# A change to a kernel

A Trainium2 kernel in raw Bass. Each change is traced through the code before it is run; then its result is given, and at the end why.

## The inputs

From the reference program:

~~~python
D_MODEL = 1024
BATCH = 1
SEQ = 128
DEPTH = 2
DEC_BATCH = 1
DEC_SEQ = 512
PAST_LEN = 128
GRID_W = 64
HEAD_DIM = 64
N_HEADS = 8
N_KV_HEADS = 2
ATTN_WIDTH = N_HEADS * HEAD_DIM
KV_WIDTH = N_KV_HEADS * HEAD_DIM
POOL_WIDTH = D_MODEL - ATTN_WIDTH
POOL_WINDOWS = (2, 4, 8, 16)
N_POOL_GROUPS = 4
POOL_GROUP_DIM = POOL_WIDTH // N_POOL_GROUPS
IN_WIDTH = ATTN_WIDTH + 2 * KV_WIDTH + POOL_WIDTH
D_FF = 2816
CONV_WIDTH = 3
Q_BLOCK = 128
ROPE_THETA = 10000.0
EPS = 1e-6
N_MOD = 6
kernel_name = 'hybrid_attn_pool_diffusion_trunk'
_drawn_inputs = setup_inputs
def setup_inputs(seed: int = 0) -> dict:
    key = jax.random.key(seed)
    ks = jax.random.split(key, 24)
    nrm = jax.random.normal
    f32 = jnp.float32
    d = D_MODEL
    return {
        'x_prompt': nrm(ks[0], (BATCH, SEQ, d), f32),
        'x_sample': nrm(ks[1], (DEC_BATCH, DEC_SEQ, d), f32),
        'cache_k': nrm(ks[2], (DEC_BATCH, DEPTH, PAST_LEN, N_KV_HEADS, HEAD_DIM), f32),
        'cache_v': nrm(ks[3], (DEC_BATCH, DEPTH, PAST_LEN, N_KV_HEADS, HEAD_DIM), f32),
        'c': nrm(ks[4], (DEC_BATCH, d), f32),
        'c_ctx': nrm(ks[5], (d,), f32),
        'w_mod': nrm(ks[6], (DEPTH, d, N_MOD * d), f32) * (0.5 * d ** -0.5),
        'b_mod': nrm(ks[7], (DEPTH, N_MOD * d), f32) * 0.01,
        'norm1_g': 1.0 + 0.05 * nrm(ks[8], (DEPTH, d), f32),
        'w_in': nrm(ks[9], (DEPTH, d, IN_WIDTH), f32) * d ** -0.5,
        'q_norm_g': 1.0 + 0.05 * nrm(ks[10], (DEPTH, HEAD_DIM), f32),
        'k_norm_g': 1.0 + 0.05 * nrm(ks[11], (DEPTH, HEAD_DIM), f32),
        'w_pool': nrm(ks[12], (DEPTH, N_POOL_GROUPS, POOL_GROUP_DIM, POOL_GROUP_DIM), f32) * POOL_GROUP_DIM ** -0.5,
        'pool_scale': 1.0 + 0.05 * nrm(ks[13], (DEPTH, POOL_WIDTH), f32),
        'w_out': nrm(ks[14], (DEPTH, d, d), f32) * d ** -0.5,
        'norm2_g': 1.0 + 0.05 * nrm(ks[15], (DEPTH, d), f32),
        'w_up': nrm(ks[16], (DEPTH, d, 2 * D_FF), f32) * d ** -0.5,
        'conv_w': nrm(ks[17], (DEPTH, CONV_WIDTH, 2 * D_FF), f32) * CONV_WIDTH ** -0.5,
        'conv_b': nrm(ks[18], (DEPTH, 2 * D_FF), f32) * 0.01,
        'w_down': nrm(ks[19], (DEPTH, D_FF, d), f32) * D_FF ** -0.5,
        'final_norm_g': 1.0 + 0.05 * nrm(ks[20], (d,), f32),
    }
def setup_inputs(seed=0):
    import zlib
    import numpy as np
    out = dict(_drawn_inputs(seed))
    spreads = {}
    factors = {'cache_k': 8.0,
     'cache_v': 6.665,
     'b_mod': 3.696,
     'q_norm_g': 8.0,
     'pool_scale': 3.926,
     'conv_b': 8.0}
    for name, (base, spread) in spreads.items():
        noise = np.random.default_rng([zlib.crc32(name.encode()), seed]).standard_normal(out[name].shape)
        drawn = base * np.exp(spread * noise) if base else spread * noise
        out[name] = __import__('jax').numpy.asarray(drawn.astype(out[name].dtype))
    for name, factor in factors.items():
        out[name] = (out[name] * factor).astype(out[name].dtype)
    return out
~~~

## The kernel

This version passes the check below. Parts that the changes do not touch are left out, as marked.

~~~python
from contextlib import ExitStack
import numpy as np
import concourse.bass as bass
from concourse import mybir
F32 = mybir.dt.float32
F32R = mybir.dt.float32r
ALU = mybir.AluOpType
ACT = mybir.ActivationFunctionType
AX_X = mybir.AxisListType.X
P = 128
HALF = P // 2
QUAD = 32
# ... lines 13 to 20 left out
    ident = np.eye(P, dtype=np.float32)
    block = np.kron(np.eye(P // head_dim), np.ones((head_dim, head_dim))).astype(np.float32)
    ones = np.ones((P, P), np.float32)
# ... lines 24 to 41 left out
def build(nc, x_prompt, x_sample, cache_k, cache_v, c, c_ctx, w_mod, b_mod, norm1_g, w_in,
          q_norm_g, k_norm_g, w_pool, pool_scale, w_out, norm2_g, w_up, conv_w, conv_b,
          w_down, final_norm_g, consts, y_prompt, y_sample, new_k, new_v):
    DEPTH, D, IN_WIDTH = w_in.shape
    TP, TS = x_prompt.shape[1], x_sample.shape[1]
    T = TP + TS
    PAST = cache_k.shape[2]
    HD = cache_k.shape[4]
# ... lines 50 to 55 left out
    NK = D // P
    NT = T // P
    NQ = AW // P
    NF = FF // P
    NG = 2
    FG = NF // NG
    N_MOD = 6
    SCALE = float(HD) ** -0.5
    assert TP == P and TS % P == 0 and KV == P and PAST == P and NF % NG == 0
    SEG = ((0, 0, TP), (1, TP, T))
    EDGE = 3 * P
    HALVES = ((0, EDGE), (EDGE, T))
    A_LO, A_HI = EDGE, T
    A_TILES, B_TILES = range(EDGE // P, NT), range(EDGE // P)
# ... lines 70 to 77 left out
    def tile_in(L):
        return L * PER_LAYER
# ... lines 80 to 83 left out
    def tile_down(L, g):
        return tile_up(L, g) + 2 * FG
# ... lines 86 to 89 left out
    with ExitStack() as ctx:
        def sb(name, shape, dt=F32, at=ctx):
            return at.enter_context(nc.sbuf_tensor(name, shape, dt))
        def sem(name):
            return ctx.enter_context(nc.semaphore(name))
        x = sb("x", [P, NK, T])
        w_raw = sb("w_raw", [P, 2, FG, P])
        w_hi = sb("w_hi", [P, 2, FG, P], F32R)
        w_lo = sb("w_lo", [P, 2, FG, P], F32R)
# ... lines 99 to 103 left out
        ident, head_ones, ones = (cst[:, i * P:(i + 1) * P] for i in range(3))
# ... lines 105 to 111 left out
        eps = sb("eps", [P, 2])
# ... lines 113 to 116 left out
        sq = sb("sq", [P, 2, T])
        ssum = sb("ssum", [P, T])
        v_feat = sb("v_feat", [P, T])
        prob = [sq[:, 0, :], sq[:, 1, :], v_feat[:, :]]
        small = sb("small", [P, 3, 4])
        rtok = sb("rtok", [P, NT])
        rq = sb("rq", [P, 2, NQ * NT * 2])
        cond_cols = ssum[:, 0:NK * QUAD].rearrange("p (k r) -> p k r", k=NK)
# ... lines 125 to 131 stand in the diff
            in_lo = sb("in_lo", [P, NK, T], F32R, at=inputs)
            with ExitStack() as own:
                xin = sb("xin", [P, NT, D], at=own)
                rows = sb("rows", [P, DEPTH, 3, P], at=own)
# ... lines 136 to 141 left out
            with ExitStack() as own:
# ... lines 143 to 150 left out
                w_third_in = [t[:, :, :].rearrange("p g t -> p (g t)")[:, 0:NK * P].rearrange("p (k n) -> p k n", k=NK)
# ... lines 152 to 164 left out
        with ExitStack() as own:
            yout = sb("yout", [P, NT, D], at=own)
            yf = sb("yf", [P, 2, T], at=own)
        pair = [ctx.enter_context(nc.psum_tensor(f"pair{i}", [P, 2 * 512], F32)) for i in range(4)]
        LIN0 = 512 - EDGE
        lin = [pair[i][:, LIN0:LIN0 + T] for i in range(4)]
        MODP = 832
        V_BMOD, V_CONVB, V_N1, V_N2, V_PS, V_QG, V_KG = (0, 0), (0, 48), (0, 92), (0, 100), (0, 108), (0, 112), (0, 113)
        V_TAP = ((1, 0), (1, NF * 2), (2, 0))
        V_FIN = (2, 44)
        N_ROWS = (114, 88, 52)
        assert 2 * NF == 44 and NK == 8
        def v(L, place, i, n=1):
            return vec[:, L, place[0], ds(place[1] + i, n)]
# ... lines 179 to 187 left out
        s_whi, s_wlo = sem("w_hi_ready"), sem("w_lo_ready")
# ... lines 189 to 194 left out
        s_sld, s_second = [sem(f"second_loaded{i}") for i in range(2)], sem("second_used")
        s_srow, s_st = sem("second_rows_copied"), sem("second_transposed")
# ... lines 197 to 203 stand in the diff
        s_nrq, s_kn, s_shuf = sem("rq_negated"), sem("key_normed"), sem("qk_shuffled")
        s_rp, s_qk = sem("rope_part"), sem("qk_ready")
# ... lines 206 to 214 left out
        s_pt, s_pte, s_o, s_ohi, s_olo = sem("prob_transposed"), sem("prob_t_ready"), sem("head_done"), sem("o_hi"), sem("o_lo")
        s_ctr, s_tap, s_silu = sem("conv_centre"), sem("conv_tap"), sem("silu_ready")
        s_act, s_ahi, s_alo = sem("act_ready"), sem("act_hi_ready"), sem("act_lo_ready")
        s_y, s_yt, s_ye, s_yn = sem("y_gained"), sem("y_transposed"), sem("y_copied"), sem("y_normed")
        s_yns = sem("y_normed_by_scalar")
# ... lines 220 to 226 left out
        def mlp_chunks(L, g):
            first = L * N_MOD + 5 + 3 * g
            return [C if C < DEPTH * N_MOD else None for C in range(first, first + 3)]
        def o_bank(pos):
            return pair[3][:, (pos % 2) * 512:(pos % 2) * 512 + NQ * P].rearrange("p (t c) -> p t c", t=NQ)
        def rq_of(sign, i):
            b, h = UNITS[i]
# ... lines 234 to 240 stand in the diff
            return E_TILE.index(n) if n in E_TILE else None
        def own_place(n):
            t = n % PER_LAYER
            if t == 2:
# ... lines 245 to 251 stand in the diff
            return upd_out(L) + (1 + g) * NK
        @block.sync
        def _(sp):
            def load_w(n, s, src, nk):
                if not isinstance(n, int) or n >= 2:
                    sp.wait_ge(s_wlo, n - 1)
                sp.dma_start(w_raw[:, s, 0:nk, :], src).then_inc(s_raw[s], 16)
# ... lines 259 to 296 left out
            for L in range(DEPTH):
# ... lines 298 to 330 left out
                for g in range(NG):
# ... lines 332 to 355 left out
                    if g + 1 < NG:
                        load_up(0, L, g + 1)
                        for s in range(2):
                            load_mod(mlp_chunks(L, g + 1)[0], s, s)
                        load_up(1, L, g + 1)
# ... lines 361 to 368 stand in the diff
        @block.gpsimd
        def _(pool):
            pool.memset(eps[:, 0:1], EPS).then_inc(s_eps, 1)
            pool.memset(eps[:, 1:2], EPS / SCALE ** 2).then_inc(s_eps, 1)
            def clear_sum(i):
                if i > 1:
                    pool.wait_ge(s_stat, i - 1)
                else:
                    pool.wait_ge(s_second, NK)
                pool.memset(ssum[:, :], 0.0).then_inc(s_ss0, 1)
            def add_squares(i, m):
                if m == 0:
                    pool.wait_ge(s_ss0, i)
                else:
                    pool.wait_ge(s_ss, adds(i - 1) + m)
                pool.wait_ge(s_sq, (i - 1) * NK + m + 1)
# ... lines 385 to 390 stand in the diff
                    pool.wait_ge(s_lin, tile_in(L))
                else:
                    pool.wait_ge(s_mfirst, NK)
                    pool.wait_ge(s_sd, 1)
                    pool.wait_ge(s_xt, NK)
                    pool.wait_ge(s_vec, DEPTH)
# ... lines 397 to 402 left out
                for g in range(NPOOL):
                    pool.wait_ge(s_u, 2 * (L * NPOOL + g + 1))
                    src, lo, hi = u[:, g, :], 0, U_W
                    for r in range(g + 1):
                        left, right = (1, 0) if r == 0 else (2 ** (r - 1), 2 ** (r - 1))
                        lo, hi = lo + left, hi - right
                        dst = tree[:, r % 2, :]
# ... lines 410 to 422 left out
                for e in range(NE):
# ... lines 424 to 428 left out
                    pool.tensor_tensor(rope[:, 1, :], rope[:, 0, :], sin, ALU.mult).then_inc(s_rp, 1)
                    pool.tensor_tensor(tgt, tgt, cos, ALU.mult).then_inc(s_rp, 1)
                    pool.wait_ge(s_rp, 2 * E + 2)
                    pool.tensor_tensor(tgt, tgt, rope[:, 1, :], ALU.add).then_inc(s_qk, 1)
# ... lines 433 to 438 stand in the diff
                        pool.wait_ge(s_silu, n + 1)
                        pool.wait_ge(s_tap, 8 * n + 8)
                        pool.tensor_tensor(silu_a[:, :], silu_a[:, :], conv[:, 1, :], ALU.mult).then_inc(s_act, 1)
# ... lines 442 to 445 left out
                                           ALU.subtract).then_inc(s_alo, 1)
# ... lines 447 to 454 stand in the diff
                act_e.wait_ge(s_raw[s], 16 * slot_loads(n, s))
                if not isinstance(n, int) or n >= 2:
                    act_e.wait_ge(s_lin, n - 1)
                act_e.activation(w_hi[:, s, 0:nk, :], w_raw[:, s, 0:nk, :], ACT.Copy).then_inc(s_whi, 1)
            def slot_loads(n, s):
                return n // 2 + 1 if isinstance(n, int) else (n - s) // 2 + 1
            def hi_own(n):
                s = n % 2
                act_e.wait_ge(s_raw[s], 16 * slot_loads(n, s))
                act_e.activation(own_place(n)[0], w_raw[:, s, 0:NK, :], ACT.Copy).then_inc(s_whi, 1)
            def hi_at(base, i, s, nk):
                act_e.wait_ge(s_raw[s], 16 * (i + (base // 2 + 1)))
                act_e.wait_ge(s_lin, 2 * i + (base + s - 1))
                act_e.activation(w_hi[:, s, 0:nk, :], w_raw[:, s, 0:nk, :], ACT.Copy).then_inc(s_whi, 1)
            def squares(i, upd, m):
                act_e.wait_ge(s_xupd, upd)
                if m >= 2:
                    act_e.wait_ge(s_ss, adds(i - 1) + m - 1)
# ... lines 473 to 481 stand in the diff
                act_e.activation(sq[:, m % 2, A_LO:A_HI], x[:, m, A_LO:A_HI], ACT.Square).then_inc(s_sqa, 1)
            def squares_b(i, upd, m):
                act_e.wait_ge(s_xupd, upd + m + 1)
                act_e.wait_ge(s_ss, adds(i - 1) + m - 1)
                act_e.activation(sq[:, m % 2, 0:EDGE], x[:, m, 0:EDGE], ACT.Square).then_inc(s_sq, 1)
            def std_a(i):
                act_e.wait_ge(s_stata, i)
                act_e.activation(rtok[:, A_TILES[0]:NT], pair[3][:, A_TILES[0]:NT], ACT.Sqrt, bias=eps[:, 0:1],
                                 scale=1.0 / D).then_inc(s_sda, 1)
            def std_b(i):
                act_e.wait_ge(s_stat, i)
                act_e.activation(rtok[:, 0:A_TILES[0]], pair[3][:, 0:A_TILES[0]], ACT.Sqrt, bias=eps[:, 0:1],
                                 scale=1.0 / D).then_inc(s_sd, 1)
            def norm(i, L, which, n, upd, early, after):
# ... lines 496 to 505 stand in the diff
                        act_e.wait_ge(s_nta, (i - 1) * NK + k + 1)
                        act_e.activation(in_hi[:, k, a:b], norm_t[:, k % 2, a:b], ACT.Identity,
                                         bias=mod[:, L, 3 * which, ci, k:k + 1]).then_inc(s_hhia, 1)
                    if k == after[0]:
                        if not early:
                            hi(n + 2, 0, NK)
# ... lines 512 to 522 stand in the diff
                        act_e.wait_ge(s_nt, 2 * (i * NK + k) + 1 + ci)
                        act_e.activation(in_hi[:, k, a:b], norm_t[:, k % 2, a:b], ACT.Identity,
                                         bias=mod[:, L, 3 * which, ci, k:k + 1]).then_inc(s_hhi, 1)
                if early:
                    act_e.wait_ge(s_raw[1], 16 * slot_loads(n + 5, 1))
                    act_e.wait_ge(s_lin, n + 2)
                    act_e.activation(w_hi[:, 1, 0:NK, :], w_raw[:, 1, 0:NK, :], ACT.Copy).then_inc(s_whi, 1)
# ... lines 530 to 569 left out
            for k in range(NK):
                act_e.wait_ge(s_xhat, k + 1)
                for ci, a, b in SEG:
                    act_e.activation(in_hi[:, k, a:b], xhat[:, k, a:b], ACT.Identity,
                                     scale=gain[:, 0, 0, ci, k:k + 1],
                                     bias=mod[:, 0, 0, ci, k:k + 1]).then_inc(s_hhi, 1)
            for L in range(DEPTH):
# ... lines 577 to 591 left out
                for n in range(N_IN):
                    N = tile_in(L) + n
# ... lines 594 to 677 left out
                for m in range(N_OUT - 2):
                    N = out + m
# ... lines 680 to 684 left out
                for g in range(NG):
                    def up_iter(j, nxt, nk, L=L, g=g):
                        n = (L * NG + g) * FG + j
                        base = tile_up(L, g)
                        for s in range(2):
# ... lines 690 to 695 left out
                            act_e.activation(conv[:, s, :], up_result(g, j, s), ACT.Identity, bias=v(L, V_CONVB, s * NF + g * FG + j),
                                             scale=v(L, V_TAP[1], s * NF + g * FG + j)).then_inc(s_ctr, 1)
# ... lines 698 to 710 left out
                    up_iter(FG - 1, tile_down(L, g), FG)
                    last = g == NG - 1 and L == DEPTH - 1
# ... lines 713 to 720 stand in the diff
                            hi(N + 2, m % 2, FG if m + 2 < NK else NK)
                        if g == NG - 1:
                            squares(2 * L + 2, upd_down(L, g) + m + 1, m)
                            if L == DEPTH - 1:
                                if m >= 2:
# ... lines 726 to 740 stand in the diff
                dve.wait_ge(s_yt, m + 1)
                dve.tensor_copy(yout[:, :, m * P:(m + 1) * P],
                                y_place(m).rearrange("p (t c) -> p t c", t=NT)).then_inc(s_ye, 1)
            def o_low(L, pos):
                b = BLOCKS[pos]
                dve.wait_ge(s_ohi, L * NT + pos + 1)
                dve.tensor_tensor(in_lo[:, 0:NQ, b * P:(b + 1) * P], o_bank(pos),
                                  in_hi[:, 0:NQ, b * P:(b + 1) * P].bitcast(F32), ALU.subtract).then_inc(s_olo, 1)
# ... lines 749 to 756 left out
            def mod_unit(C, k, s, conds=(0, 1)):
                if C is None:
                    return
                half = k // 2 if isinstance(k, int) else (k - s) // 2
# ... lines 761 to 785 left out
            def mod_finish(C):
# ... lines 787 to 797 left out
                else:
                    dve.wait_ge(s_mred, C - 3)
                    for r in range(P // QUAD):
                        rows_ = slice(r * QUAD, (r + 1) * QUAD)
                        sums = pair[2][rows_, MODP:MODP + 2 * D // QUAD].rearrange("p (i k r) -> p i k r", i=2, r=P // QUAD)
                        bias = vec[rows_, L, V_BMOD[0], V_BMOD[1] + ch * NK:V_BMOD[1] + (ch + 1) * NK]
# ... lines 804 to 813 left out
            def norm(i, L, which, n, res, C, early, after):
                def scaled(k, half):
                    for ci, a, b in SEG_A if half == 0 else SEG_B:
                        if k >= 2:
                            if half == 0:
                                dve.wait_ge(s_ha, (i - 1) * NK + k - 1)
                            else:
                                dve.wait_ge(s_h, 2 * (i * NK + k - 2) + 1 + ci)
                        dve.scalar_tensor_tensor(out=norm_t[:, k % 2, a:b], in0=x[:, k, a:b],
                                                 scalar=gain[:, L, which, ci, k:k + 1], in1=lin[3][:, a:b],
                                                 op0=ALU.mult, op1=ALU.mult).then_inc(s_nta if half == 0 else s_nt, 1)
                def low(k, half):
                    for ci, a, b in SEG_A if half == 0 else SEG_B:
                        if half == 0:
# ... lines 828 to 830 left out
                        dve.scalar_tensor_tensor(out=in_lo[:, k, a:b], in0=norm_t[:, k % 2, a:b],
# ... lines 832 to 849 stand in the diff
                for k in range(NK):
                    if k + 1 < NK:
                        scaled(k + 1, 0)
                    low(k, 0)
                    if k == after[0]:
                        residual_b(n, 0, *res, NK - 2)
                        if not early:
# ... lines 857 to 866 stand in the diff
                for k in range(NK):
                    if k + 1 < NK:
                        scaled(k + 1, 1)
                    low(k, 1)
# ... lines 871 to 876 stand in the diff
                    ins = dve.scalar_tensor_tensor(out=x[:, m, a:b], in0=lin[s][:, a:b],
                                                   scalar=mod[:, L, ch, ci, m:m + 1], in1=x[:, m, a:b],
                                                   op0=ALU.mult, op1=ALU.add)
                ins.then_inc(s_xa, 1)
            def residual_b(N, s, L, ch, m):
                dve.wait_ge(s_lin, N + 1)
                for ci, a, b in SEG_B:
                    ins = dve.scalar_tensor_tensor(out=x[:, m, a:b], in0=lin[s][:, a:b],
                                                   scalar=mod[:, L, ch, ci, m:m + 1], in1=x[:, m, a:b],
                                                   op0=ALU.mult, op1=ALU.add)
                ins.then_inc(s_xupd, 1)
# ... lines 888 to 925 left out
            for L in range(DEPTH):
# ... lines 927 to 968 left out
                for n in range(N_IN):
                    N = tile_in(L) + n
# ... lines 971 to 1030 left out
                for m in range(N_OUT - 2):
                    N = tile_out(L) + m
# ... lines 1033 to 1042 left out
                for g in range(NG):
                    base = tile_up(L, g)
# ... lines 1045 to 1076 left out
                    up_iter(9, base + 20, NK)
                    mod_finish(B)
# ... lines 1079 to 1086 stand in the diff
                        if 1 <= m <= 4:
                            for s in range(2):
                                mod_unit(C, 2 * (m - 1) + s, s)
                        if m == 4:
                            mod_part_sums(C)
                        if m == NK - 1:
# ... lines 1093 to 1108 stand in the diff
                passes = ((w_hi, rhs_hi), (w_hi, rhs_lo), (w_lo, rhs_hi))
                for r, (w, rhs) in enumerate(passes):
                    for a, e in HALVES:
                        ins = pe.matmul(dst[:, a:e], w[:, s, k, :], rhs[:, kk, a:e],
                                        start=first and r == 0, stop=last and r == 2)
                return ins
            def linear(n, s, nk, rhs_hi, rhs_lo, dst=None, wait_k=None, order=None):
                pe.wait_ge(s_wlo, n + 1)
# ... lines 1117 to 1122 left out
            def product(dst, w, rhs, start, stop, halves=HALVES):
                for a, e in halves:
                    ins = pe.matmul(dst[:, a:e], w, rhs[:, a:e], start=start, stop=stop)
                return ins
# ... lines 1127 to 1138 left out
            def linear_third(n, nk, rhs_hi, rhs_lo, dst):
# ... lines 1140 to 1144 left out
                pe.wait_ge(s_wlo, n + 1)
# ... lines 1146 to 1148 left out
            HALF_A, HALF_B = HALVES[1:], HALVES[:1]
            def last_two(i, n, upd, nk, rhs_hi, rhs_lo, order, C):
                for s in range(2):
                    pe.wait_ge(s_wlo, n + s + 1)
# ... lines 1153 to 1158 stand in the diff
                                          at == nk - 1 and r == 2, HALF_A)
                    ins.then_inc(s_lina, 1)
# ... lines 1161 to 1203 stand in the diff
                        product(dst, w[:, k, :], in_hi[:, k, :], k == 0, False, HALF_B)
                        product(dst, l[:, k, :], in_hi[:, k, :], False, False, HALF_B)
                    pe.wait_ge(s_h, 2 * (i * NK + k + 1))
                    for dst, w in ((lin[0], w0), (lin[1], w1)):
# ... lines 1208 to 1237 stand in the diff
                                    start=True, stop=True)
                return ins
            def spread_half(i, half):
                if half == 0:
                    pe.wait_ge(s_rstda, i)
                    spread_tiles(A_TILES).then_inc(s_bca, 1)
# ... lines 1244 to 1258 stand in the diff
                pe.wait_ge(s_mpart, C - 3)
                pe.wait_ge(s_mod, C)
                pe.matmul(pair[2][:, MODP:MODP + 2 * D // QUAD], fold, mod_part[:, :, :].rearrange("p i b -> p (i b)"),
                          start=True, stop=True).then_inc(s_mred, 1)
            def keep_busy(n):
                for _ in range(n):
                    pe.matmul(pair[2][:, 0:P], ident, ident, start=True, stop=True)
            def y_transpose(m):
                pe.wait_ge(s_y, m + 1)
                if m >= 2:
                    pe.wait_ge(s_ye, m - 1)
# ... lines 1270 to 1275 stand in the diff
            def mod_first(k):
                pe.wait_ge(s_first[k], 16)
                for j in range(4):
                    ins = pe.matmul(pair[0][j * QUAD:(j + 1) * QUAD, 0:512], cond_cols[:, k, :],
# ... lines 1280 to 1343 left out
            for L in range(DEPTH):
                if L == 0:
                    pe.wait_ge(s_mod, 2)
                    linear_pair(tile_in(L), NK, in_hi, in_lo, *h_wait(2 * L))
                    mod_second(0)
# ... lines 1349 to 1355 stand in the diff
                    else:
                        pe.wait_ge(s_free, L * (N_IN - NPOOL) + n - 1 - IN_K)
                    linear(tile_in(L) + n, n % 2, NK, in_hi, in_lo)
# ... lines 1359 to 1460 left out
                for m in range(N_OUT - 2):
                    if m >= 2:
                        pe.wait_ge(s_xupd, upd_out(L) + m - 1)
                    linear(tile_out(L) + m, m % 2, NK, in_hi, in_lo, wait_k=out_wait if m == 0 else None, order=out_order)
                last_two(2 * L + 1, tile_out(L) + N_OUT - 2, upd_out(L), NK, in_hi, in_lo, out_order, 4 if L == 0 else None)
                for g in range(NG):
                    base = tile_up(L, g)
                    A, B, C = mlp_chunks(L, g)
                    def up_iter(j, L=L, g=g, base=base):
                        for s in range(2):
# ... lines 1471 to 1477 stand in the diff
                            pe.wait_ge(s_xupd, upd_down(L, g - 1) + NK - 1 + s)
                            linear(base + s, s, NK, in_hi, in_lo)
# ... lines 1480 to 1486 left out
                    up_iter(FG - 1)
# ... lines 1488 to 1495 stand in the diff
                            pe.wait_ge(s_xupd, upd_down(L, g) + m - 1)
                        linear(down + m, m % 2, FG, act_hi, act_lo,
# ... lines 1498 to 1511 stand in the diff
    import numpy as _np
# ... lines 1513 to 1532 left out
~~~

## The check

Each version is built for the chip and then run in the instruction-level simulator with its race detector on. The run must end, and the outputs must be finite and agree with the reference within bounds. A version can fail by a data race, a semaphore race, a deadlock, NaN or inf, wrong values, a read of memory that it has not written, or a refusal by the build. The simulator fills memory that was never written with NaN and refuses most reads of bytes that still belong to an earlier tile.

## Change 1, to the kernel above

~~~diff
--- before.py
+++ after.py
@@ -125,7 +125,7 @@
         first_rows = mod_acc[:, 1, 0:512]
         second_place = [t[:, :, :].rearrange("p s d -> p (s d)") for t in (mod_raw, mod_acc)]
         second_rows = mod_acc[:, 0, 0:512]
-        Y_SCALAR, Y_VECTOR = [1, 3], [0, 2, 4]
+        Y_SCALAR, Y_VECTOR = [4, 1], [3, 0, 2]
         XE_SCALAR, XE_VECTOR = [4, 6], [0, 1, 2, 3, 5, 7]
         with ExitStack() as inputs:
             in_hi = sb("in_hi", [P, NK, T], F32R, at=inputs)
@@ -197,7 +197,9 @@
         s_xupd, s_sq, s_ss, s_ss0 = sem("x_updated"), sem("squares_ready"), sem("squares_summed"), sem("sum_cleared")
         s_stat, s_sd, s_rstd, s_bc = sem("stat_done"), sem("std_ready"), sem("rstd_ready"), sem("rstd_spread")
         s_nt, s_hhi, s_h = sem("normed"), sem("h_hi_ready"), sem("h_ready")
-        s_lina, s_xa, s_sqa = sem("lin_a_done"), sem("x_a_updated"), sem("squares_a_ready")
+        s_lina, s_xa, s_sqa, s_ssa = sem("lin_a_done"), sem("x_a_updated"), sem("squares_a_ready"), sem("squares_a_summed")
+        s_ya, s_yta, s_y7, s_yt7 = sem("y_a_gained"), sem("y_a_transposed"), sem("y_b_gained"), sem("y_b_transposed")
+        s_ye7 = sem("y_b_copied")
         s_stata, s_sda, s_rstda, s_bca = sem("stat_a_done"), sem("std_a_ready"), sem("rstd_a_ready"), sem("rstd_a_spread")
         s_nta, s_hhia, s_ha = sem("normed_a"), sem("h_a_hi_ready"), sem("h_a_ready")
         s_qsq, s_qst, s_qsd, s_qrs = sem("qk_squared"), sem("qk_stat"), sem("qk_std"), sem("qk_rstd_ready")
@@ -234,7 +236,14 @@
             at = (h // 2 * NT + b) * 2 + h % 2
             return rq[:, sign, at:at + 1]
         def y_place(m):
-            return pair[0 if m == NK - 1 else 2 + m % 2][:, 0:T]
+            return pair[2 + m % 2][:, 0:T]
+        def n_copied(b):
+            return NK - 2 if b in A_TILES else NK - 1
+        def y_rest(b):
+            if b in A_TILES:
+                at = 512 + (b - A_TILES[0]) * 2 * P
+                return pair[2][:, at:at + 2 * P]
+            return pair[3][:, 512 + b * P:512 + (b + 1) * P]
         def up_result(g, j, s):
             return lin[2 + s if g == 0 and isinstance(j, int) and j == 1 else s]
         def e_of(n):
@@ -245,7 +254,7 @@
                 return w_third_in
             return w_own_up[2 * (t - N_IN - N_OUT):2 * (t - N_IN - N_OUT) + 2]
         def adds(i):
-            return i * (NK - 2) + (1 if i == 2 * DEPTH else 0)
+            return i * NK - (1 if i == 2 * DEPTH else 0)
         def upd_out(L):
             return L * (1 + NG) * NK
         def upd_down(L, g):
@@ -361,8 +370,8 @@
                     elif L + 1 < DEPTH:
                         for n in range(4):
                             load_in(L + 1, n)
-            for b in Y_VECTOR:
-                sp.wait_ge(s_yn, Y_VECTOR.index(b) + 1)
+            for i, b in enumerate(Y_VECTOR):
+                sp.wait_ge(s_yn, i + 1)
                 dst = y_prompt[0] if b == 0 else y_sample[0, (b - 1) * P:b * P, :]
                 sp.dma_start(dst, yout[:, b, :]).then_inc(s_out, 16)
             sp.wait_ge(s_out, 16 * (NT + 2 * DEPTH))
@@ -385,6 +394,14 @@
                 pool.tensor_tensor(ssum[:, :], ssum[:, :], sq_slot(m), ALU.add).then_inc(s_ss, 1)
             def sq_slot(m):
                 return sq[:, m % 2, :]
+            def add_halves(i):
+                pool.wait_ge(s_ss, adds(i - 1) + NK - 2)
+                pool.wait_ge(s_sqa, 2 * i - 1)
+                pool.tensor_tensor(ssum[:, A_LO:A_HI], ssum[:, A_LO:A_HI], sq[:, 0, A_LO:A_HI], ALU.add).then_inc(s_ssa, 1)
+                for m in range(NK - 2, NK if i < 2 * DEPTH else NK - 1):
+                    pool.wait_ge(s_ss, adds(i - 1) + m)
+                    pool.wait_ge(s_sq, (i - 1) * NK + m + 1)
+                    pool.tensor_tensor(ssum[:, 0:EDGE], ssum[:, 0:EDGE], sq[:, m % 2, 0:EDGE], ALU.add).then_inc(s_ss, 1)
             pool.memset(cond_cols, 0.0).then_inc(s_c32z, 1)
             for L in range(DEPTH):
                 if L > 0:
@@ -433,6 +450,7 @@
                 clear_sum(2 * L + 1)
                 for m in range(NK - 2):
                     add_squares(2 * L + 1, m)
+                add_halves(2 * L + 1)
                 for g in range(NG):
                     def gate(j, L=L, g=g):
                         n = (L * NG + g) * FG + j
@@ -447,8 +465,9 @@
                     with pool.Fori(0, FG) as j:
                         gate(j)
                 clear_sum(2 * L + 2)
-                for m in range(NK - 2 if L + 1 < DEPTH else NK - 1):
+                for m in range(NK - 2):
                     add_squares(2 * L + 2, m)
+                add_halves(2 * L + 2)
         @block.scalar
         def _(act_e):
             def hi(n, s, nk):
@@ -473,9 +492,6 @@
                 elif i > 1:
                     act_e.wait_ge(s_stat, i - 1)
                 act_e.activation(sq[:, m % 2, :], x[:, m, :], ACT.Square).then_inc(s_sq, 1)
-            def std(i):
-                act_e.wait_ge(s_stat, i)
-                act_e.activation(rtok[:, :], pair[3][:, 0:NT], ACT.Sqrt, bias=eps[:, 0:1], scale=1.0 / D).then_inc(s_sd, 1)
             def squares_a(i, m):
                 act_e.wait_ge(s_xa, 2 * (i - 1) + m - (NK - 3))
                 act_e.wait_ge(s_ss, adds(i - 1) + m - 1)
@@ -496,10 +512,10 @@
                 if early:
                     hi_own(n + 2)
                 squares_a(i, NK - 2)
+                squares_a(i, NK - 1)
+                std_a(i)
                 if early:
                     hi_own(n + 3)
-                squares_a(i, NK - 1)
-                std_a(i)
                 act_e.wait_ge(s_mod, L * N_MOD + 3 * which + 1)
                 for k in range(NK):
                     for ci, a, b in SEG_A:
@@ -512,11 +528,9 @@
                         squares_b(i, upd, NK - 2)
                     if k == after[1]:
                         squares_b(i, upd, NK - 1)
-                    if early and k == NK - 2:
-                        std_b(i)
                 if not early:
                     hi(n + 3, 1, NK)
-                    std_b(i)
+                std_b(i)
                 hi_own(n + 4)
                 for k in range(NK):
                     for ci, a, b in SEG_B:
@@ -713,8 +727,7 @@
                     down = tile_down(L, g)
                     if g == NG - 1:
                         act_e.preload_act_table(ACT.Sqrt)
-                    split = g == NG - 1 and not last
-                    for m in range(NK - 2 if split else NK):
+                    for m in range(NK - 2 if g == NG - 1 else NK):
                         N = down + m
                         act_e.wait_ge(s_lin, N + 1)
                         if N + 2 < DEPTH * PER_LAYER:
@@ -726,15 +739,36 @@
                                     act_e.wait_ge(s_yt, m - 1)
                                 act_e.activation(yf[:, m % 2, :], x[:, m, :], ACT.Copy,
                                                  scale=v(0, V_FIN, m)).then_inc(s_y, 1)
-                    if split:
+                    if g == NG - 1 and not last:
                         norm(2 * L + 2, L + 1, 0, down + NK - 2, upd_down(L, g), False, (3, 7))
-            std(2 * DEPTH)
-            act_e.wait_ge(s_rstd, 2 * DEPTH + 1)
-            act_e.wait_ge(s_ye, NK)
-            for b in Y_SCALAR:
-                act_e.activation(yout[:, b, :], yout[:, b, :], ACT.Copy, scale=rtok[:, b:b + 1]).then_inc(s_yns, 1)
+            i, upd = 2 * DEPTH, upd_down(DEPTH - 1, NG - 1)
+            def gained(m, a, b, upto, sem_):
+                act_e.wait_ge(s_yt, upto)
+                act_e.activation(yf[:, m % 2, a:b], x[:, m, a:b], ACT.Copy, scale=v(0, V_FIN, m)).then_inc(sem_, 1)
+            def scaled(b):
+                act_e.activation(yout[:, b, 0:n_copied(b) * P], yout[:, b, 0:n_copied(b) * P], ACT.Copy, scale=rtok[:, b:b + 1])
+                act_e.activation(yout[:, b, n_copied(b) * P:D], y_rest(b), ACT.Copy,
+                                 scale=rtok[:, b:b + 1]).then_inc(s_yns, 1)
                 act_e.wait_ge(s_yns, Y_SCALAR.index(b) + 1)
                 act_e.dma_start(y_sample[0, (b - 1) * P:b * P, :], yout[:, b, :]).then_inc(s_out, 16)
+            for m in (NK - 2, NK - 1):
+                squares_a(i, m)
+                gained(m, A_LO, A_HI, m - 1, s_ya)
+            std_a(i)
+            act_e.wait_ge(s_rstda, i)
+            act_e.wait_ge(s_yta, 1)
+            act_e.wait_ge(s_ye, NK - 2)
+            scaled(Y_SCALAR[0])
+            squares_b(i, upd, NK - 2)
+            gained(NK - 2, 0, EDGE, NK - 3, s_y7)
+            act_e.wait_ge(s_xupd, upd + NK)
+            gained(NK - 1, 0, EDGE, NK - 2, s_y7)
+            squares_b(i, upd, NK - 1)
+            std_b(i)
+            act_e.wait_ge(s_rstd, i + 1)
+            act_e.wait_ge(s_yt7, 2)
+            act_e.wait_ge(s_ye7, 1)
+            scaled(Y_SCALAR[1])
         @block.vector
         def _(dve):
             def y_copy(m):
@@ -832,18 +866,14 @@
                                                  scalar=mod[:, L, 3 * which, ci, k:k + 1],
                                                  in1=in_hi[:, k, a:b].bitcast(F32),
                                                  op0=ALU.add, op1=ALU.subtract).then_inc(s_ha if half == 0 else s_h, 1)
-                def recip_b():
-                    dve.wait_ge(s_sd, i + 1)
-                    dve.reciprocal(rtok[:, 0:A_TILES[0]], rtok[:, 0:A_TILES[0]]).then_inc(s_rstd, 1)
                 if early:
                     lo(n + 2, 0, NK)
                 residual_a(i, 0, *res, NK - 2)
                 mod_finish(C)
                 residual_a(i, 1, *res, NK - 1)
+                recip_a(i)
                 if early:
                     lo(n + 3, 1, NK)
-                dve.wait_ge(s_sda, i)
-                dve.reciprocal(rtok[:, A_TILES[0]:NT], rtok[:, A_TILES[0]:NT]).then_inc(s_rstda, 1)
                 dve.wait_ge(s_bca, i)
                 dve.wait_ge(s_gain, 2 * L + which + 1)
                 scaled(0, 0)
@@ -857,10 +887,8 @@
                             lo(n + 2, 0, NK)
                     if k == after[1]:
                         residual_b(n + 1, 1, *res, NK - 1)
-                    if early and k == NK - 2:
-                        recip_b()
+                recip_b(i)
                 if not early:
-                    recip_b()
                     lo(n + 3, 1, NK)
                 dve.wait_ge(s_bc, i + 1)
                 scaled(0, 1)
@@ -871,6 +899,12 @@
                 lo(n + 4, 0, NK)
                 if early:
                     lo(n + 5, 1, NK)
+            def recip_a(i):
+                dve.wait_ge(s_sda, i)
+                dve.reciprocal(rtok[:, A_TILES[0]:NT], rtok[:, A_TILES[0]:NT]).then_inc(s_rstda, 1)
+            def recip_b(i):
+                dve.wait_ge(s_sd, i + 1)
+                dve.reciprocal(rtok[:, 0:A_TILES[0]], rtok[:, 0:A_TILES[0]]).then_inc(s_rstd, 1)
             def residual_a(i, s, L, ch, m):
                 dve.wait_ge(s_lina, 2 * (i - 1) + s + 1)
                 for ci, a, b in SEG_A:
@@ -1079,8 +1113,7 @@
                     up_iter(FG - 1, base + 2 * FG, FG)
                     down = tile_down(L, g)
                     dve.wait_ge(s_mod, (L + 1) * N_MOD)
-                    split = g == NG - 1 and L + 1 < DEPTH
-                    for m in range(NK - 2 if split else NK):
+                    for m in range(NK - 2 if g == NG - 1 else NK):
                         residual(down + m, m % 2, L, 5, m)
                         if down + m + 2 < DEPTH * PER_LAYER:
                             lo(down + m + 2, m % 2, FG if m + 2 < NK else NK)
@@ -1093,16 +1126,32 @@
                             mod_finish(C)
                         if L == DEPTH - 1 and g == NG - 1 and m > 1:
                             y_copy(m - 2)
-                    if split:
+                    if g == NG - 1 and L + 1 < DEPTH:
                         norm(2 * L + 2, L + 1, 0, down + NK - 2, (L, 5), C, False, (3, 7))
-            y_copy(NK - 2)
-            y_copy(NK - 1)
-            dve.wait_ge(s_sd, 2 * DEPTH + 1)
-            dve.reciprocal(rtok[:, :], rtok[:, :]).then_inc(s_rstd, 1)
-            dve.wait_ge(s_rstd, 2 * DEPTH + 1)
-            dve.wait_ge(s_ye, NK)
-            for b in Y_VECTOR:
-                dve.tensor_scalar(yout[:, b, :], yout[:, b, :], rtok[:, b:b + 1], None, ALU.mult).then_inc(s_yn, 1)
+            i, last = 2 * DEPTH, tile_down(DEPTH - 1, NG - 1) + NK - 2
+            def scaled(b):
+                dve.tensor_scalar(yout[:, b, 0:n_copied(b) * P], yout[:, b, 0:n_copied(b) * P], rtok[:, b:b + 1], None, ALU.mult)
+                dve.tensor_scalar(yout[:, b, n_copied(b) * P:D], y_rest(b), rtok[:, b:b + 1], None, ALU.mult).then_inc(s_yn, 1)
+            residual_a(i, 0, DEPTH - 1, 5, NK - 2)
+            y_copy(NK - 4)
+            residual_a(i, 1, DEPTH - 1, 5, NK - 1)
+            y_copy(NK - 3)
+            recip_a(i)
+            dve.wait_ge(s_rstda, i)
+            dve.wait_ge(s_yta, 1)
+            dve.wait_ge(s_ye, NK - 2)
+            scaled(Y_VECTOR[0])
+            residual_b(last, 0, DEPTH - 1, 5, NK - 2)
+            dve.wait_ge(s_yt7, 1)
+            dve.tensor_copy(yout[:, 0:A_TILES[0], (NK - 2) * P:(NK - 1) * P],
+                            pair[2][:, 0:EDGE].rearrange("p (t c) -> p t c", t=A_TILES[0])).then_inc(s_ye7, 1)
+            residual_b(last + 1, 1, DEPTH - 1, 5, NK - 1)
+            recip_b(i)
+            dve.wait_ge(s_rstd, i + 1)
+            dve.wait_ge(s_yt7, 2)
+            dve.wait_ge(s_ye7, 1)
+            for b in Y_VECTOR[1:]:
+                scaled(b)
         @block.tensor
         def _(pe):
             def split_matmul(dst, s, k, rhs_hi, rhs_lo, kk, first, last):
@@ -1153,6 +1202,8 @@
                     pe.wait_ge(s_xupd, upd + NK - 3 + s)
                     if s == 1:
                         mod_reduce(C)
+                        if i == 2 * DEPTH:
+                            y_transpose(NK - 4)
                     for at, k in enumerate(order):
                         for r, (w, rhs) in enumerate(((w_hi, rhs_hi), (w_hi, rhs_lo), (w_lo, rhs_hi))):
                             ins = product(lin[s], w[:, s, k, :], rhs[:, k, :], at == 0 and r == 0,
@@ -1161,43 +1212,53 @@
                 for s in range(2):
                     for at, k in enumerate(order):
                         if s == 0:
-                            if at == 1:
-                                stat_half(i, 0, 0)
-                            if at == 3:
-                                stat_half(i, 0, 1)
-                            if at == 5:
+                            if at == (2 if i < 2 * DEPTH else 4):
+                                stat_half(i, 0)
+                            if at == 5 and i < 2 * DEPTH:
                                 spread_half(i, 0)
+                        if i == 2 * DEPTH and (s, at) in y_hooks:
+                            y_hooks[s, at]()
                         for r, (w, rhs) in enumerate(((w_hi, rhs_hi), (w_hi, rhs_lo), (w_lo, rhs_hi))):
                             ins = product(lin[s], w[:, s, k, :], rhs[:, k, :], at == 0 and r == 0,
                                           at == nk - 1 and r == 2, HALF_B)
                     ins.then_inc(s_lin, 1)
-            def first_three(i, n, weights):
+            def first_three(i, n, weights, early):
                 (w0, l0), (w1, l1), (w2, l2) = weights
                 def hi_a(k):
                     pe.wait_ge(s_hhia, (i - 1) * NK + k + 1)
                 def lo_a(k):
                     pe.wait_ge(s_ha, (i - 1) * NK + k + 1)
-                pe.wait_ge(s_wlo, n + 1)
+                def third_a():
+                    pe.wait_ge(s_whi, n + 3)
+                    for k in range(NK):
+                        product(lin[2], w2[:, k, :], in_hi[:, k, :], k == 0, False, HALF_A)
+                        product(lin[2], w2[:, k, :], in_lo[:, k, :], False, False, HALF_A)
+                together = ((lin[0], w0, l0), (lin[1], w1, l1)) if early else ((lin[0], w0, l0),)
+                pe.wait_ge(s_wlo, n + len(together))
                 for k in range(NK):
                     hi_a(k)
-                    product(lin[0], w0[:, k, :], in_hi[:, k, :], k == 0, False, HALF_A)
-                    product(lin[0], l0[:, k, :], in_hi[:, k, :], False, False, HALF_A)
+                    for dst, w, l in together:
+                        product(dst, w[:, k, :], in_hi[:, k, :], k == 0, False, HALF_A)
+                        product(dst, l[:, k, :], in_hi[:, k, :], False, False, HALF_A)
                     lo_a(k)
-                    product(lin[0], w0[:, k, :], in_lo[:, k, :], False, k == NK - 1, HALF_A)
-                    if k == 1:
-                        stat_half(i, 1, 0)
-                    if k == 4:
-                        stat_half(i, 1, 1)
+                    for dst, w, l in together:
+                        product(dst, w[:, k, :], in_lo[:, k, :], False, k == NK - 1, HALF_A)
+                    if k == 5:
+                        stat_half(i, 1)
+                if not early:
+                    third_a()
                 spread_half(i, 1)
-                pe.wait_ge(s_whi, n + 3)
-                for k in range(NK):
-                    product(lin[2], w2[:, k, :], in_hi[:, k, :], k == 0, False, HALF_A)
-                    product(lin[2], w2[:, k, :], in_lo[:, k, :], False, False, HALF_A)
-                pe.wait_ge(s_wlo, n + 2)
-                for k in range(NK):
-                    product(lin[1], w1[:, k, :], in_hi[:, k, :], k == 0, False, HALF_A)
-                    product(lin[1], l1[:, k, :], in_hi[:, k, :], False, False, HALF_A)
-                    product(lin[1], w1[:, k, :], in_lo[:, k, :], False, k == NK - 1, HALF_A)
+                if early:
+                    third_a()
+                else:
+                    pe.wait_ge(s_wlo, n + 2)
+                    for k in range(NK):
+                        product(lin[1], w1[:, k, :], in_hi[:, k, :], k == 0, False, HALF_A)
+                        product(lin[1], l1[:, k, :], in_hi[:, k, :], False, False, HALF_A)
+                        product(lin[1], w1[:, k, :], in_lo[:, k, :], False, k == NK - 1, HALF_A)
+                def third_b(k):
+                    product(lin[2], w2[:, k, :], in_hi[:, k, :], k == 0, False, HALF_B)
+                    product(lin[2], w2[:, k, :], in_lo[:, k, :], False, False, HALF_B)
                 for k in range(NK):
                     pe.wait_ge(s_hhi, 2 * (i * NK + k + 1))
                     for dst, w, l in ((lin[0], w0, l0), (lin[1], w1, l1)):
@@ -1208,30 +1269,33 @@
                         ins = product(dst, w[:, k, :], in_lo[:, k, :], False, k == NK - 1, HALF_B)
                         if k == NK - 1:
                             ins.then_inc(s_lin, 1)
-                for k in range(NK):
-                    product(lin[2], w2[:, k, :], in_hi[:, k, :], k == 0, False, HALF_B)
-                    product(lin[2], w2[:, k, :], in_lo[:, k, :], False, False, HALF_B)
+                    if early:
+                        third_b(k)
+                if not early:
+                    for k in range(NK):
+                        third_b(k)
                 pe.wait_ge(s_wlo, n + 3)
                 for k in range(NK):
                     ins = product(lin[2], l2[:, k, :], in_hi[:, k, :], False, k == NK - 1)
                 ins.then_inc(s_lin, 1)
-            def stat_half(i, half, part):
+            def stat_half(i, half):
                 tiles = A_TILES if half == 0 else B_TILES
-                if part == 0:
+                if half == 0:
+                    pe.wait_ge(s_ssa, i)
+                    if i % 2 == 1:
+                        pe.wait_ge(s_olo, (i // 2 + 1) * NT)
+                    if i == 2 * DEPTH:
+                        pe.wait_ge(s_ye, NK - 2)
+                else:
                     pe.wait_ge(s_ss, adds(i))
-                    if half == 0 and i % 2 == 1:
-                        pe.wait_ge(s_olo, (i // 2 + 1) * NT)
-                if half == 0:
-                    pe.wait_ge(s_sqa, 2 * i - 1 + part)
-                else:
-                    pe.wait_ge(s_sq, i * NK - 1 + part)
-                for p, squares in enumerate((ssum[:, :], sq[:, 0, :]) if part == 0 else (sq[:, 1, :],)):
+                parts = (ssum[:, :], sq[:, 1, :]) if half == 0 or i == 2 * DEPTH else (ssum[:, :],)
+                for p, squares in enumerate(parts):
+                    if p == 1:
+                        pe.wait_ge(*((s_sqa, 2 * i) if half == 0 else (s_sq, i * NK)))
                     for b in tiles:
                         ins = pe.matmul(pair[3][:, b:b + 1], squares[:, b * P:(b + 1) * P], ones[:, 0:1],
-                                        start=part == 0 and p == 0 and b == tiles[0], stop=part == 1,
-                                        skip_group_check=True)
-                if part == 1:
-                    ins.then_inc(s_stata if half == 0 else s_stat, 1)
+                                        start=p == 0 and b == tiles[0], stop=p == len(parts) - 1, skip_group_check=True)
+                ins.then_inc(s_stata if half == 0 else s_stat, 1)
             def spread_tiles(tiles):
                 for b in tiles:
                     ins = pe.matmul(lin[3][:, b * P:(b + 1) * P], rtok[:, b:b + 1].to_broadcast([P, P]), ident,
@@ -1244,15 +1308,6 @@
                 else:
                     pe.wait_ge(s_rstd, i + 1)
                     spread_tiles(B_TILES).then_inc(s_bc, 1)
-            def stat(i):
-                pe.wait_ge(s_ss, adds(i))
-                for part, squares in enumerate((ssum[:, :], sq[:, (NK - 1) % 2, :])):
-                    if part == 1:
-                        pe.wait_ge(s_sq, i * NK)
-                    for b in range(NT):
-                        ins = pe.matmul(pair[3][:, b:b + 1], squares[:, b * P:(b + 1) * P], ones[:, 0:1],
-                                        start=part == 0 and b == 0, stop=part == 1, skip_group_check=True)
-                ins.then_inc(s_stat, 1)
             def mod_reduce(C):
                 if C is None:
                     return
@@ -1270,6 +1325,21 @@
                 for b in range(NT):
                     ins = pe.transpose(y_place(m)[:, b * P:(b + 1) * P], yf[:, m % 2, b * P:(b + 1) * P], ident)
                 ins.then_inc(s_yt, 1)
+            def y_transpose_a():
+                pe.wait_ge(s_ya, 2)
+                pe.wait_ge(s_ye, NK - 3)
+                for b in A_TILES:
+                    for m in (NK - 2, NK - 1):
+                        ins = pe.transpose(y_rest(b)[:, m % 2 * P:(m % 2 + 1) * P], yf[:, m % 2, b * P:(b + 1) * P], ident)
+                ins.then_inc(s_yta, 1)
+            def y_transpose_b(m):
+                pe.wait_ge(s_y7, m - (NK - 3))
+                pe.wait_ge(s_ye, NK - 2)
+                for b in B_TILES:
+                    dst = pair[2][:, b * P:(b + 1) * P] if m == NK - 2 else y_rest(b)
+                    ins = pe.transpose(dst, yf[:, m % 2, b * P:(b + 1) * P], ident)
+                ins.then_inc(s_yt7, 1)
+            y_hooks = {(0, 0): lambda: y_transpose(NK - 3), (0, 6): y_transpose_a, (1, 5): lambda: y_transpose_b(NK - 2)}
             def h_wait(i):
                 return (lambda k: pe.wait_ge(s_hhi, 2 * (i * NK + k + 1)),
                         lambda k: pe.wait_ge(s_h, 2 * (i * NK + k + 1)))
@@ -1349,7 +1419,8 @@
                     linear_third(tile_in(L) + 2, NK, in_hi, in_lo, lin[2])
                     mod_second(1)
                 else:
-                    first_three(2 * L, tile_in(L), [(w_hi[:, s, :, :], w_lo[:, s, :, :]) for s in range(2)] + [w_third_in])
+                    first_three(2 * L, tile_in(L), [(w_hi[:, s, :, :], w_lo[:, s, :, :]) for s in range(2)] + [w_third_in],
+                                False)
                 for n in range(3, N_IN):
                     if n - 2 < IN_K:
                         pe.wait_ge(s_u, 2 * (L * NPOOL + n - 1))
@@ -1471,7 +1542,7 @@
                             pe.wait_ge(s_tap, 8 * j + (8 * (L * NG + g) * FG - 4 + 4 * s))
                             linear(2 * j + (base + s), s, NK, in_hi, in_lo)
                     if g == 0:
-                        first_three(2 * L + 1, base, [own_place(base + t) for t in range(3)])
+                        first_three(2 * L + 1, base, [own_place(base + t) for t in range(3)], True)
                         linear(base + 3, 1, NK, in_hi, in_lo, lin[3])
                     else:
                         for s in range(2):
@@ -1488,8 +1559,7 @@
                     down = tile_down(L, g)
                     done = (L * NG + g) * FG
                     last = L == DEPTH - 1 and g == NG - 1
-                    split = g == NG - 1 and not last
-                    for m in range(NK - 2 if split else NK):
+                    for m in range(NK - 2 if g == NG - 1 else NK):
                         if m < 2:
                             pe.wait_ge(s_tap, 8 * (done + FG) - 4 * (1 - m))
                         else:
@@ -1498,14 +1568,12 @@
                                wait_k=(lambda k: pe.wait_ge(s_alo, done + k + 1)) if m == 0 else None)
                         if last and m >= 2:
                             y_transpose(m - 2)
-                    if split:
+                    if g == NG - 1:
                         last_two(2 * L + 2, down + NK - 2, upd_down(L, g), FG, act_hi, act_lo, range(FG), C)
-                    elif not last:
+                    else:
                         mod_reduce(C)
-            y_transpose(NK - 2)
-            pe.wait_ge(s_ye, NK - 2)
-            stat(2 * DEPTH)
-            y_transpose(NK - 1)
+            y_transpose_b(NK - 1)
+            stat_half(2 * DEPTH, 1)
 _INS = ['x_prompt', 'x_sample', 'cache_k', 'cache_v', 'c', 'c_ctx', 'w_mod', 'b_mod', 'norm1_g', 'w_in', 'q_norm_g',
         'k_norm_g', 'w_pool', 'pool_scale', 'w_out', 'norm2_g', 'w_up', 'conv_w', 'conv_b', 'w_down', 'final_norm_g']
 def kernel(**inputs):
~~~

### Trace

1. The diff, hunk by hunk.
- Output tiles: `Y_SCALAR` is [4, 1], `Y_VECTOR` [3, 0, 2].
- Six new semaphores: s_ssa, s_ya, s_yta, s_y7, s_yt7, s_ye7.
- `y_place` uses only pair[2] and pair[3]. `y_rest` gives tiles 3, 4 to pair[2] columns 512:1024 and tiles 0 to 2 to pair[3] columns 512:896.
- `adds(i)` is 8i, less 1 at i = 4. Sync follows the new tile order.
- Pool: new `add_halves` on ssum and sq.
- ScalarE: `std` goes, `std_a`/`std_b` move, new tail.
- VectorE: `recip_a`/`recip_b` split out, new tail.
- TensorE: `last_two` hooks, `first_three` with `early`, `stat_half` in one piece, `stat` removed, partial y transposes.

2. Geometry. T = 640, EDGE = 384, LIN0 = 128. A pair has two 2 KiB banks: columns 0:512 and 512:1024. Half B of a lin is columns 128:512 (first bank), half A 512:768 (second). Statistics sit in pair[3] columns 0:5, first bank.

3. Do the s_ss counts hold? Each i adds m = 0..5, then `add_halves` increments for 6 and 7, so 8; i = 4 stops at m = 6, so 24 + 7 = 31 = `adds(4)`. The A add waits `adds(i - 1) + NK - 2` and `2 * i - 1`, so six adds and square 6. The B adds wait +6, then +7. Every Pool read of ssum follows a semaphore wait on its writer. s_ssa gains one per i. Closed.

4. Are all squares counted once? Half A: ssum covers m = 0..6, and `sq[:, 1, :]` covers m = 7 after `s_sqa` 2i. Half B for i < 4: all eight are in ssum. Half B for i = 4: ssum holds seven, and the second part waits `s_sq` 32. Pool's B adds touch columns 0:384 while TensorE reads 384:640. Slot 0 is rewritten for m = 6 after `adds(i - 1) + 5`, when m = 4 was added. `clear_sum` waits s_stat, which follows both halves. Closed.

5. Are accumulation bits right? Half 0 starts at tile 3 and clears the bank; tile 4 overwrites; the second part adds. Half 1 starts at tile 0 and clears the A bits, not the data; it writes the bank that `std_a` reads, so `std_a` must have read. In a norm, `hi_a(5)` precedes it, and that follows `std_a`. At the end, s_y7 is raised by ScalarE only after `act_e.wait_ge(s_rstda, i)`, itself after s_sda. Closed.

6. Can the norms lock up? In `last_two`, the half-0 statistic waits on residual_a, squares_a and Pool; `mod_reduce(C)` was already issued, so `mod_finish` can end. `std_a` and `recip_a` now precede `hi_own(n + 3)` and `lo(n + 3, 1, NK)`, so `spread_half` at 5 is served.
In `first_three`, `stat_half(i, 1)` at k = 5 waits for squares_b(7). The even norm emits that after ScalarE's k = 7. ScalarE and VectorE get there through s_nta and s_ha, with no later TensorE work needed. The odd norm's `after` is left out, but no printed k in that loop needs later TensorE work either.
Non-early: `third_a` waits s_whi n + 3, supplied by `hi_own(n + 4)` after `std_b`, whose s_stat is already issued. The second weight's lo follows `recip_b`. Early: both los precede the A loop. Pool blocks in `add_halves` before the gates, which no norm awaits. Closed.

7. Early `first_three` writes lin[0] and lin[1] half A together. Old contents were read by `residual_a`, which precedes s_hhia. `third_b(k)` follows waits on `s_hhi` and `s_h` for that k. The last l2 product ends both groups of lin[2]. Closed.

8. Final y, first part. The loop transposes 0..3; `last_two` does 4 before s = 1; hook (0, 0) does 5. Transpose 4 needs s_y 5 and s_ye 3; transpose 5 needs s_y 6 and s_ye 4. VectorE does residual_a(6) at s_lina 7, y_copy(4), residual_a(7) at 8, y_copy(5): each is met. Statistic half 0 waits `s_ye` 6, so y_copy(5) has left pair[3]. `y_transpose_a` waits `s_ye` 5, so y_copy(4) has left pair[2], and s_ya 2. C is None here, so no modulation sum uses that bank. ScalarE rewrites yf slots only after s_yt 5 and 6. Closed.

9. Final y, second part. residual_b(6) gives upd + 7; ScalarE squares and gains it, s_y7 = 1; hook (1, 5) transposes into pair[2] 0:384; s_yt7 = 1; VectorE copies, s_ye7 = 1, then residual_b(7) at the second s_lin. ScalarE waits upd + 8, s_y7 = 2; TensorE transposes 7 into pair[3]'s second bank, then the statistic, s_stat 4; `std_b`, s_sd 5; `recip_b`, s_rstd 5. No cycle.
Bytes of yout: A tiles hold 768 columns copied plus 256 from y_rest; B tiles 896 plus 128. Both sum to 1024.

10. Output transfers: VectorE posts s_yn for 3, 0, 2 in Sync's order; ScalarE waits s_yns 1 and 2. The first of each pair of scalings has no increment; the Trainium skill's page on PSUM states the ScalarE and VectorE queues are strict FIFO, and the increment rides the second. Five y transfers remain, matching `NT`. Closed.

11. Do engines meet in one PSUM bank? TensorE writes pair[2]'s first bank while the scalings read its second: apart. `std_b` reads pair[3]'s first bank: apart from y_rest. But `scaled(3)` on VectorE reads pair[2] 512:768 and `scaled(4)` on ScalarE reads 768:1024: one bank, both released by s_rstda, s_yta and s_ye, nothing between them. Tile 1 against tiles 0 and 2 repeats this in pair[3]'s second bank. The Trainium skill's page on PSUM says that ScalarE and VectorE reads of one bank and quadrant at once raise PSUM_COLLISION. On the chip this is a real hazard. In the check it matters only if the detector treats two reads of disjoint columns as a conflict; no byte is written in either access, so a conventional race rule finds none. This stays open.

12. Legality: one PSUM input per VectorE instruction, fp32 throughout, and each transpose stays within a bank. `y_hooks` is defined before `last_two` is called, and `recip_a` before the tail.

13. Weighing: counts, order and bytes close everywhere. The riskiest new access is the pair of unordered reads of pair[2]'s second bank; `y_transpose_a`'s increment of s_yta closes the write against both reads, but nothing parts the reads. The forecast is a pass, with a PSUM bank conflict as the main alternative.

Verdict before the run: it passes the check (chance of passing: 64 in 100).

### Result

The version failed with a data race.

~~~text
PsumBankConflict: PSUM bank conflict (core 0): DVE READ(pair2) and the earlier Activation READ(pair2) both use PSUM bank 5, partitions 0-31, and nothing orders them: the earlier instruction is Activation instruction #701 and engine DVE is only synchronized with Activation instructions through #699.
Prior Instruction I-2806 : ACT Activation out=[dt.float32@yout_set+4864:[[5120, 128], [1, 256]]] in=[dt.float32@pair2_set+768:[[1024, 128], [1, 256]], 0, dt.float32@rtok_set+4:[[5, 128], [1, 1]], 0] func=ActivationFunctionType.Copy  update:S[y_normed_by_scalar]++1
Current Instruction I-6003 : DVE TensorScalarPtr out=[dt.float32@yout_set+3840:[[5120, 128], [1, 256]]] in=[dt.float32@pair2_set+512:[[1024, 128], [1, 256]], dt.float32@rtok_set+3:[[5, 128], [1, 1]]] op0=AluOpType.mult reverse0=False op1=AluOpType.bypass reverse1=False apply_transpose=False is_tensor_scalar_addr=False is_scalar_tensor_tensor=False is_tensor_tensor_scan=False negate_second_output=False  update:S[y_normed]++1
~~~

## Trying a fix

Step 11 found it: PSUM bank 5 is pair[2] 512:1024; the Activation read at 768 is `scaled(4)`'s, the DVE read at 512 is `scaled(3)`'s. Separate banks cure both this and its pair[3] repeat: ScalarE's tiles 4 and 1 move to pair[0] and pair[1].

~~~diff
--- before.py
+++ after.py
@@ -243,6 +243,6 @@
             if b in A_TILES:
                 at = 512 + (b - A_TILES[0]) * 2 * P
-                return pair[2][:, at:at + 2 * P]
-            return pair[3][:, 512 + b * P:512 + (b + 1) * P]
+                return pair[0 if b in Y_SCALAR else 2][:, at:at + 2 * P]
+            return pair[1 if b in Y_SCALAR else 3][:, 512 + b * P:512 + (b + 1) * P]
         def up_result(g, j, s):
             return lin[2 + s if g == 0 and isinstance(j, int) and j == 1 else s]
~~~

Each engine's remainder reads now have a bank of their own. The risk is the new homes: `residual_a` last reads the second banks of pair[0] and pair[1], and s_xa 7 and 8 reach TensorE through `squares_a` and s_ya 2 before the transposes. The open half-B sums sit in the first banks. No count changes. A second fault hidden in the new tail is the main remaining doubt. Chance of passing: 82 in 100.

The patched version passed the check.

The pass confirms that separate banks end the conflict without a new wait; on a chip the patched version was not run. The patch cures the fault: `scaled(4)` and `scaled(3)` may still overlap, and no part of the change is given up. The pair[3] line mends tile 1 against tiles 0 and 2, a place no message had named; that line was not tested alone.

## Why change 1 failed

The deciding rule is in the message and on the Trainium skill's page on PSUM: ScalarE and VectorE reads of one bank and quadrant conflict even on disjoint columns, and on a chip reads that collide raise an error and can return wrong data. Before the change, VectorE's `y_copy` alone emptied PSUM into `yout`, and both engines scaled `yout[:, b, :]` in SBUF.

The trace in hindsight. Step 11 found the pair and gave the skill's rule, then discounted it: "no byte is written in either access, so a conventional race rule finds none". That assumed, unchecked, that the detector needs a write to see a conflict. The check lists a data race as a failure without limiting it to written bytes, and the page cited in step 11 includes reads against reads. The forecast should have been a failure by a data race.

Step 13 rightly said that `s_yta` closes TensorE's write against both reads and that nothing parts the reads. Its claim that "counts, order and bytes close everywhere" contradicts this, and the forecast of a pass does not follow from it.

To carry over. When a change lets two of TensorE, ScalarE and VectorE access PSUM at the same time, compute each operand's bank and quadrants and require an order, separate banks or separate quadrants, even for two reads of disjoint columns.
